# A change to a kernel

A Trainium2 kernel in Tile. Each change is traced through the code before it is run; then its result is given, and at the end why.

## The inputs

From the reference program:

~~~python
D_MODEL = 1024
BATCH = 1
SEQ = 256
DEPTH = 1
CHUNK = 64
Q_BLOCK = 128
HEAD_DIM = 64
D_MIX = D_MODEL
SB_HEADS = 8
SB_WIDTH = SB_HEADS * HEAD_DIM
RW_WIDTH = D_MIX - SB_WIDTH
RW_HEADS = RW_WIDTH // HEAD_DIM
DECAY_LORA = 64
AAA_LORA = 64
GATE_LORA = 128
RW_PROJ = 3 * RW_WIDTH + DECAY_LORA + AAA_LORA + GATE_LORA
PROJ_WIDTH = 3 * SB_WIDTH + RW_PROJ
D_FF = 2816
FFN_HALF = 0.5
RMS_EPS = 1e-6
LNX_EPS = 64e-5
GRID_W = 64
CTX_LEN = 256
EPS = 1e-6
N_HEADS = 8
HEAD_DIM_2 = D_MODEL // 16
QK_W = N_HEADS * 2 * HEAD_DIM_2
V_W = N_HEADS * 2 * HEAD_DIM_2
ATTN_SCALE = HEAD_DIM_2 ** -0.5
ROT_FREQS = HEAD_DIM_2 // 4
ROPE_BASE = 10000.0
LAMBDA_STD = 0.1
F_GROUPS = 4
F_GROUP_DIM = D_MODEL // 8
F_W = F_GROUPS * F_GROUP_DIM
Q_OFF = 0
K_OFF = Q_OFF + QK_W
V_OFF = K_OFF + QK_W
F_OFF = V_OFF + V_W
GA_OFF = F_OFF + F_W
GF_OFF = GA_OFF + D_MODEL
PROJ_W = GF_OFF + D_MODEL
N_GROUPS = 4
EXPERTS_PER_GROUP = 4
N_EXPERTS = N_GROUPS * EXPERTS_PER_GROUP
def setup_inputs(seed=0):
    out = dict(first_inputs(seed))
    for name, value in second_inputs(seed + 1).items():
        if name != "x":
            out[name + "_2"] = value
    return out
def setup_inputs(seed=0):
    import zlib
    import numpy as np
    out = dict(_drawn_inputs(seed))
    spreads = {}
    factors = {'sb_q_norm': 3.624,
     'sb_k_norm': 3.914,
     'rw_w2': 5.597,
     'rw_a0': 3.681,
     'rw_k_k': 4.615,
     'rw_k_a': 3.308,
     'rw_ln_w': 3.91,
     'rw_ln_b': 8.0,
     'norm_ffn2': 3.319,
     'b_mod_2': 3.524,
     'norm1_g_2': 8.0,
     'norm2_g_2': 6.545,
     'lam_q1_2': 64.0,
     'lam_k1_2': 64.0,
     'lam_q2_2': 5.192,
     'lam_k2_2': 4.702,
     'subln_g_2': 8.0,
     'b_router_group_2': 8.0,
     'b_router_expert_2': 8.0,
     'final_g_2': 8.106}
    for name, (base, spread) in spreads.items():
        noise = np.random.default_rng([zlib.crc32(name.encode()), seed]).standard_normal(out[name].shape)
        drawn = base * np.exp(spread * noise) if base else spread * noise
        out[name] = __import__('jax').numpy.asarray(drawn.astype(out[name].dtype))
    for name, factor in factors.items():
        out[name] = (out[name] * factor).astype(out[name].dtype)
    return out
~~~

## The kernel

This version passes the check below. Parts that the changes do not touch are left out, as marked.

~~~python
import itertools
import math
from contextlib import ExitStack
import numpy as np
import concourse.bass as bass
import concourse.tile as tile
from concourse import mybir
F32 = mybir.dt.float32
F32R = mybir.dt.float32r
I32 = mybir.dt.int32
AF = mybir.ActivationFunctionType
OP = mybir.AluOpType
# ... lines 13 to 17 left out
BIG = 1024.0
# ... lines 19 to 27 left out
def constants():
# ... lines 29 to 53 left out
    for nm, a in (("cn", np.cos(ang) / 16.0), ("sn", -np.sin(ang) / 16.0)):
        c[nm] = a.reshape(2, 128, 256).transpose(1, 0, 2).reshape(128, 512)
# ... lines 56 to 58 left out
    col = (np.arange(256) % 64).astype(np.float32)[:, None] * inv[None]
    cs = np.concatenate([np.cos(row), np.cos(row), np.cos(col), np.cos(col)], 1)
    sn = np.concatenate([-np.sin(row), np.sin(row), -np.sin(col), np.sin(col)], 1)
# ... lines 62 to 74 left out
CFG = dict(
    w={"c": 21.4, "z": 6.45, "t": 3.54, "x": 0.93, "u": 0.77, "p": 1.74, "q": 5.56, "e": 7, "a": 3.58,
       "v": 0.58, "o": 2.14, "g": 16.23, "m0": 0.93, "m": 4.02, "ss": 1.8, "prep": 20, "nt": 27.85, "c2": 1.01,
       "od": 1.94, "gp": 8.5, "gb": 1.04, "vx": 0.63, "vu": 0.93, "ot": 2.37, "lo": 0.49, "lm": 1.64,
       "xv": 0.31, "tf": 3.04},
    hp=100, hot={"r": 100, "c": 50, "w": 100, "a": 50},
    nm=17, m1=4,
    order=("sssssssssssssssssssssssssssssssssrrssssPrrrrrrrsrrrrrVrrrrrrrrrrrvvvvvvvvvvvvrvrvrvrvGarvrvvrvarrvrr"
           "rrrrrabbrrrrrrrbmCWrrrrmmaammabbbamaababbabrrmmambbrrarrmmarrbrampmbbpppaambmpppppaabbcwwwwbmwwwwbmw"
# ... lines 84 to 92 stand in the diff
def body(tc, I, out, dbg=None, stop=None, R=None):
    nc = tc.nc
    es = ExitStack()
    with es:
        try:
            _body(tc, nc, es, I, out, dbg or {}, stop, dict(CFG, **(R or {})))
        except Stop:
            pass
def _body(tc, nc, es, I, out, dbg, stop, R):
    pool = lambda name, bufs, **k: es.enter_context(tc.tile_pool(name=name, bufs=bufs, **k))
    cp = pool("cst", 1)
# ... lines 104 to 107 left out
    split = hs.enter_context(tc.tile_pool(name="split", bufs=1, reuse_waits="tile"))
    ph = ExitStack()
    es.enter_context(ph)
    PE, ACT, DVE, POOL = nc.tensor, nc.scalar, nc.vector, nc.gpsimd
    P = {"s": "", "tag": {"a": "s", "b": "s", "p": "r", "g": "r"}, "ps": 0, "n": 0, "n2": 0, "busy": False}
    gens, prio = {}, {}
    def phase(name):
        ph.close()
        P["pool"] = ph.enter_context(tc.tile_pool(name=name, bufs=1, reuse_waits="tile"))
        P["psum"] = ph.enter_context(tc.tile_pool(name="ps" + name, bufs=1, space=PSUM, reuse_waits="tile"))
# ... lines 118 to 120 left out
    def a4(name, dt=F32):
        return P["att"].tile([128, 1024], dt, name=name, tag="a4", bufs=R["att"]["4"])
    def a2(name, dt=F32):
        return P["att"].tile([128, 512], dt, name=name, tag="a2", bufs=R["att"]["2"])
    def alloc(kind, w, name, dt, tag=None):
        if kind == "2" and P.get("ffn2"):
            return a2(name, dt)
        t = (P["tag"].get(P["s"], P["s"]) if tag is None else tag) + kind
        if t not in P["b"]:
            t = kind
# ... lines 131 to 136 stand in the diff
        return alloc("1", 256, name, dt, tag)
    def sm(name, w=16):
        assert w <= 32
        return alloc("m", 32, name, F32, None)[:, :w]
    def pa(name):
        t = pp.tile([128, 512], F32, name=name, tag="A", bufs=4)
        return t
    def pc(name, t):
        t = P["psum"].tile([128, 1024], F32, name=name, tag=t, bufs=1)
# ... lines 146 to 150 left out
    def pc2(name, t=None):
        if t is None:
# ... lines 153 to 157 left out
        return [P["psum"].tile([128, 512], F32, name=name, tag=f"{t}{n}", bufs=1) for n in range(2)]
    def start(key, g, off=None):
        gens[key], prio[key] = g, None if off is None else tc.cur_priority + off
    def step(key, n=None):
        s0, p0 = P["s"], tc.cur_priority
        P["s"] = key
        if prio[key] is not None:
# ... lines 165 to 170 left out
    def f32(ap):
        return ap.bitcast(F32)
# ... lines 173 to 180 left out
    mm = PE.matmul
    def mm3(o, l, r, first, last):
        mm(o, l[0], r[0], start=first, stop=False)
        mm(o, l[0], r[1], start=False, stop=False)
        mm(o, l[1], r[0], start=False, stop=last)
    nraw = [0]
    def raw_tile():
        return st.tile([128, 2048], F32, name="raw", tag="raw", bufs=R["raw"])
# ... lines 189 to 191 left out
            raw = P["raw1"].tile([128, 2048], F32, name="rawa", tag="rawa", bufs=n[0])
# ... lines 193 to 200 left out
        raw = raw_tile()
# ... lines 202 to 206 left out
    def split_w(raw, i, sub=None, later=False):
        hi, lo = (split.tile([128, 1024], F32R, name=n, tag=n, bufs=R["hi"]) for n in ("hi", "lo"))
        r = raw[:, 1024 * i:1024 * i + 1024]
        with tc.high_priority(R["hp"] if P["ps"] else 1):
            ACT.activation(hi, r, AF.Copy)
            low = lambda: (sub or DVE).tensor_tensor(lo, r, f32(hi), op=OP.subtract)
            if not later:
                low()
        return hi, lo, low
    def picker(hl_, n):
        per = 1024 // n
        def w(k):
            s_ = slice(n * (k % per), n * (k % per) + n)
            return hl_[k // per][0][:, s_], hl_[k // per][1][:, s_]
        return w
    def chunk(src, nk, n):
        raw = load(src, nk, n)
        return picker([split_w(raw, i) for i in range(nk * n // 1024)], n)
    def cols(w, c0, n, k0=0, nk=8):
        return chunk(w[k0 * 128:(k0 + nk) * 128, c0:c0 + n], nk, n)
    def fm256(w, c0, h, l, nk=8, wk=None, ps=None):
        wk = wk() if wk else cols(w, c0, 256, 0, nk)
        ps = pa("pj") if ps is None else ps
        for f in range(2):
            for k in range(nk):
                wh, wl = wk(k)
# ... lines 233 to 238 stand in the diff
        P["busy"] = True
        wk = cols(w, c0, 256)
        ps = pa("pj")
        for f in range(2):
            for k in range(8):
                wh, wl = wk(k)
                s_ = slice(128 * f, 128 * f + 128)
                mm3(ps[:, 256 * f:256 * f + 256], (wh[:, s_], wl[:, s_]), (h(k), l(k)), k == 0, k == 7)
# ... lines 247 to 250 left out
    def proj_tm_steps(w, c0, h, l, ps):
        for kh in range(2):
# ... lines 253 to 255 left out
            wk = cols(w, c0, 512, 4 * kh, 4)
            for k in range(4):
                K = 4 * kh + k
                wh, wl = wk(k)
                for b in range(2):
                    s = slice(128 * b, 128 * b + 128)
                    mm(ps[b], h(K)[:, s], wh, start=K == 0, stop=False)
                    mm(ps[b], h(K)[:, s], wl, start=False, stop=False)
                    mm(ps[b], l(K)[:, s], wh, start=False, stop=K == 7)
# ... lines 265 to 298 left out
    def proj_tm(w, c0, h, l, ps, pre=None):
        for kh in range(2):
            wk = pre[kh]() if pre else cols(w, c0, 512, 4 * kh, 4)
            for k in range(4):
                K = 4 * kh + k
                wh, wl = wk(k)
# ... lines 305 to 310 left out
    def last3(wk, lh, ps, first, last):
        for b in range(len(ps)):
            for n in range(2):
                s_ = slice(512 * n, 512 * n + 512)
                for f in range(2):
                    wh, wl = wk(f)
                    mm3(ps[b][n], lh(f, b), (wh[:, s_], wl[:, s_]), first and f == 0, last and f == 1)
    def down256(w, j, lh, ps, first, last, by_block=False):
        wk = chunk(w[256 * j:256 * j + 256, :], 2, 1024)
# ... lines 320 to 322 left out
        for f, b in [(f, b) for f in range(2) for b in range(len(ps))]:
            wh, wl = wk(f)
            hh, ll = lh(f, b)
            for n in range(2):
                s_ = slice(512 * n, 512 * n + 512)
                mm(ps[b][n], hh, wh[:, s_], start=first and f == 0, stop=False)
                mm(ps[b][n], hh, wl[:, s_], start=False, stop=False)
            for n in range(2):
                s_ = slice(512 * n, 512 * n + 512)
                mm(ps[b][n], ll, wh[:, s_], start=False, stop=last and f == 1)
# ... lines 333 to 338 left out
    def run(g, n=None):
        k = 0
        while n is None or k < n:
# ... lines 342 to 347 left out
    c1 = cp.tile([128, CST1.shape[1]], F32, name="c1")
    vec = cp.tile([128, NV], F32, name="vec")
    C = lambda k: c1[:, OFF1[k][0]:OFF1[k][0] + OFF1[k][1]]
    V = lambda k, i=0, n=1: vec[:, VEC[k][0] + i:VEC[k][0] + i + n]
    x = []
    nc.sync.dma_start(vec, I["vecs"])
    for b in range(2):
        xb = cp.tile([128, D], F32, name=f"x{b}")
        nc.sync.dma_start(xb, I["x"][128 * b:128 * b + 128, :])
        x.append(xb)
    c1dma = lambda: nc.sync.dma_start(c1, I["cst1"])
    ones = cp.tile([128, 128], F32, name="ones")
    POOL.memset(ones, 1.0)
# ... lines 361 to 367 stand in the diff
    nones = cp.tile([128, 128], F32, name="nones")
    POOL.memset(nones, -1.0)
    tt = DVE.tensor_tensor
    top, bot = slice(0, 64), slice(64, 128)
    halves = (top, bot)
    def rsqrt(o, ss, scale, eps, n):
        ms = sm("ms", n)
        DVE.tensor_scalar(ms, ss, scale, eps, op0=OP.mult, op1=OP.add)
        POOL.tensor_tensor(o, ms, nhalf[:, :n], op=OP.pow)
    def mean_square(o, xb, scratch):
        ss, ms = sm("ss", 2), sm("ms", 1)
        for n in range(2):
            s_ = slice(512 * n, 512 * n + 512)
            ACT.activation(scratch[:, s_], xb[:, s_], AF.Square, scale=1.0 / 32, accum_out=ss[:, n:n + 1])
        POOL.tensor_scalar(ms, ss[:, 0:1], EPS, ss[:, 1:2], op0=OP.add, op1=OP.add)
        POOL.tensor_tensor(o, ms, nhalf[:, :1], op=OP.pow)
    def normed(xs, name):
        res, rss = [], []
        for b in range(2):
            xn, rs = t4(name), sm("rs", 1)
            mean_square(rs, xs[b], xn)
            res.append(xn)
            rss.append(rs)
        for b in range(2):
            for n in range(2):
# ... lines 393 to 410 stand in the diff
                PE.transpose(tslot(pss, k)[:, 128 * b:128 * b + 128], xn[b][:, 128 * k:128 * k + 128], ident)
        for k in range(8):
            src = tslot(pss, k)
            if bias is None:
                ACT.activation(h(k), src, AF.Copy, scale=sc(k))
                DVE.scalar_tensor_tensor(l(k), src, sc(k), f32(h(k)), op0=OP.mult, op1=OP.subtract)
            else:
                t = t1("tmod")
# ... lines 419 to 430 stand in the diff
        def square(b, n):
            ACT.activation(part(xn[b], n), part(xs[b], n), AF.Square, scale=1.0 / 32, accum_out=ss[b][:, n:n + 1])
        def rstd(b):
            ms = sm("ms", 1)
            POOL.tensor_scalar(ms, ss[b][:, 0:1], EPS, ss[b][:, 1:2], op0=OP.add, op1=OP.add)
            POOL.tensor_tensor(rs[b], ms, nhalf[:, :1], op=OP.pow)
        def scaled(b, n):
            DVE.tensor_scalar(part(xn[b], n), part(xs[b], n), rs[b], None, op0=OP.mult)
        def transposed(b):
            for k in range(8):
                PE.transpose(tslot(pss, k)[:, 128 * b:128 * b + 128], xn[b][:, 128 * k:128 * k + 128], ident)
        with tc.manual_schedule(engines={mybir.EngineType.Activation, mybir.EngineType.DVE, mybir.EngineType.Pool}):
            if evac is None:
                silu_c()
            raw, raw1 = load(src[0], nk, n, 2 if evac is None else 1), load(src[1], nk, n)
            ws = [None, None]
            for b in range(2):
                for m in range(2):
                    if evac:
                        evac(b, m)
                    if evac and (b, m) == R["f0"]:
                        ws[0] = split_w(raw, 0, None, True)
# ... lines 453 to 456 left out
            if ws[0] is None:
                ws[0] = split_w(raw, 0, None, True)
            ws[0][2]()
# ... lines 460 to 463 left out
            ts, lows = {}, []
            def low(k):
                if bias is None:
                    DVE.scalar_tensor_tensor(l(k), tslot(pss, k), sc(k), f32(h(k)), op0=OP.mult, op1=OP.subtract)
                else:
                    tt(l(k), ts[k], f32(h(k)), op=OP.subtract)
            for k in range(8):
                if k == fk:
                    ws[1] = split_w(raw, 1, POOL if R["fp"] else None)
                ps = tslot(pss, k)
                if bias is None:
                    ACT.activation(h(k), ps, AF.Copy, scale=sc(k))
                    low(k)
                else:
                    ts[k] = t1("tmod")
                    DVE.tensor_scalar(ts[k], ps, sc(k), bias(k), op0=OP.mult, op1=OP.add)
                    ACT.activation(h(k), ts[k], AF.Copy)
                    if k:
                        low(k - 1)
# ... lines 483 to 497 stand in the diff
        pend = None
        def down(j, hT, order=False):
            s_ = lambda f, b: slice(256 * f + 128 * b, 256 * f + 128 * b + 128)
            down256(wd, j, lambda f, b: (hT[0][:, s_(f, b)], hT[1][:, s_(f, b)]), acc, j == 0, j == nch - 1, order)
# ... lines 502 to 515 stand in the diff
            yield
        down(*pend, True)
        def add(b, n):
            o = xs[b][:, 512 * n:512 * n + 512]
            DVE.scalar_tensor_tensor(o, acc[b][n], 0.5, o, op0=OP.mult, op1=OP.add)
        M["evac"] = add
        yield
    SC = cp.tile([128, 8, 32], F32, name="SC")
    def silu_c():
        POOL.memset(SC, 0.0)
        for r, nm in ((0, "c"), (1, "cc")):
            ACT.activation(SC[:, :, r], V(nm, 0, 8), AF.Silu)
    modF = cp.tile([128, 3, 4, 4, 2], F32, name="modF")
    sh2p, sc2p, n2p = (cp.tile([128, 8], F32, name=n) for n in ("sh2p", "sc2p", "n2p"))
    mrow, mods, M = {}, {}, {}
    def mod_split(c):
        t = t2("brow")
        nc.sync.dma_start(t, bass.AP(tensor=I["brow"].tensor, offset=I["brow"].offset + 2048 * (c - 1),
                                     ap=[[512, 4], [0, 32], [1, 512]]))
        tt(t, t, mrow[c], op=OP.add)
        h_, l_ = t2("mh", F32R), t2("ml", F32R)
        split2(h_, l_, t)
# ... lines 538 to 547 left out
    def mod_bcast(hl_, j):
        pg, q = pa("gbp"), slice(32 * j, 32 * j + 1)
# ... lines 550 to 552 left out
    w2i = I["w_in_2"]
    col = lambda t: (lambda k: t[:, k:k + 1])
# ... lines 555 to 571 left out
    def modulation():
        mrs = [cp.tile([128, 512], F32, name=f"modr{i}") for i in range(2)]
        for c in range(3):
            mr = mrs[c % 2]
            for kh in range(2):
                ps = pa("modp")
                for k in range(4 * kh, 4 * kh + 4):
                    wm = loaded.pop((c, k), None)
                    if wm is None:
                        todo.remove((c, k))
                        raw = st.tile([128, 2048], F32, name="raw", tag="raw", bufs=R["raw"])
# ... lines 583 to 600 left out
            if c == 0:
                for r, p in ((0, ""), (1, "c")):
                    modv(p + "sh1", 0, r)
                    modv(p + "sc1", 1, r, "g1n")
            yield
        modv("sh2", 3, 0)
        modv("sc2", 4, 0, "g2n")
        yield
# ... lines 609 to 615 stand in the diff
            ss = sm("ssc", 1)
            ACT.activation(K4[b], K4[2 + b], AF.Square, accum_out=ss)
            rsqrt(rs[:, b:b + 1], ss, 1.0 / D, EPS, 1)
            DVE.tensor_scalar(K4[2 + b], K4[2 + b], rs[:, b:b + 1], None, op0=OP.mult)
        yield wait("c")
        for kp in range(4):
# ... lines 622 to 627 left out
            for kk in range(2):
                k = 2 * kp + kk
                t = t1("tmod")
                DVE.tensor_scalar(t, ps[:, 256 * kk:256 * kk + 256], mods["csc1"][:, k:k + 1], mods["csh1"][:, k:k + 1],
                                  op0=OP.mult, op1=OP.add)
                ACT.activation(h(k), t, AF.Copy)
                tt(l(k), t, f32(h(k)), op=OP.subtract)
            yield 0.5
        yield wait("c2")
        for i in range(4):
            ps = yield from fm256_steps(w2i, 1024 + 256 * i, h, l)
# ... lines 639 to 645 stand in the diff
            ACT.activation(K4[2 + b][:, 512 * n:512 * n + 512], ps[b], AF.Copy)
    start("m", modulation())
    KcT, Vc = K4[0:2], K4[2:4]
    phase("ffn")
    gain = lambda k: (lambda i: V(k, i))
    pre = lead(x, [I[n][:, 0:256] for n in ("ffn1_gate", "ffn1_up")], 8, 256, gain("n1"), fk=2)
    for i, _ in enumerate(swiglu(x, gain("n1"), I["ffn1_gate"], I["ffn1_up"], I["ffn1_down"], pre)):
# ... lines 653 to 659 stand in the diff
    psq = {c: fm256(I["w_in"], c, M["hT"], M["lT"], 8, w) for c, w in zip(FIRST, (w0, w1))}
    phase("mid")
    win = I["w_in"]
    v16 = lambda t, i: t[:, 512 * i:512 * i + 512].rearrange("p (n t) -> p n t", t=64)
    v8 = lambda t: t.rearrange("p (n t) -> p n t", t=128)
    h8 = lambda t: t.rearrange("p (h v) -> p h v", h=8)
    bc = lambda t: t[:, :, None].to_broadcast([128, 8, 64])
    c32 = lambda t: t.rearrange("p (n t) -> p n t", t=32)
    omu = cp.tile([128, 14], F32, name="omu")
    DVE.tensor_scalar(omu, V("mu", 0, 14), -1.0, 1.0, op0=OP.mult, op1=OP.add)
    def shift_mix(ps, xo, mu0):
        uom = [(ps[:, 256 * j:256 * j + 256], xo[:, 256 * j:256 * j + 256], mu0 + j) for j in range(2)]
        for u, o, m in uom:
            ACT.activation(o, u, AF.Copy, scale=omu[:, m:m + 1])
# ... lines 674 to 677 left out
    def win256(c):
        return psq[c] if c in psq else (yield from fm256_steps(win, c, M["hT"], M["lT"]))
    def proj4(c0, mu0, name, xo=None):
        xo = xo or t4(name)
        for i in range(2):
            ps = yield from win256(c0 + 256 * i)
            shift_mix(ps, xo[:, 512 * i:512 * i + 512], mu0 + 2 * i)
        M[name] = xo
        done()
    def rwkv():
        hT, lT = M["hT"], M["lT"]
        w2a = t2("w2a")
        nc.sync.dma_start(w2a[0:64], I["rw_w2"])
        nc.sync.dma_start(w2a[64:128], I["rw_a2"])
        xW = t2("xW")
        ps = yield from win256(3072)
# ... lines 694 to 701 left out
        sw, av = t4("sw"), t4("av")
# ... lines 703 to 722 left out
        for i in range(2):
            ps = pa("ssp")
            s_ = slice(512 * i, 512 * i + 512)
# ... lines 726 to 731 left out
        DVE.tensor_tensor_scan(cs, E1, sw, 0.0, op0=OP.mult, op1=OP.add)
        tt(sw, cs, sw, op=OP.subtract)
        ACT.activation(sq, sq, AF.Ln)
        ACT.activation(sq, sq, AF.Exp, scale=-0.5)
        ACT.activation(sw, sw, AF.Exp, scale=-KAP)
        ACT.activation(E1, cs, AF.Exp, scale=-KAP)
        ACT.activation(cs, cs, AF.Exp, scale=KAP)
        E2, E3 = cs, sw
        tt(kk, kk, sq, op=OP.mult)
# ... lines 741 to 746 left out
        tt(kf, kf, xK, op=OP.mult)
        tt(av, kk, av, op=OP.mult)
# ... lines 749 to 812 left out
        ps = pa("zp")
# ... lines 814 to 817 left out
        ps = pa("tp")
# ... lines 819 to 821 left out
        tt(T2, Tm, ps, op=OP.add)
# ... lines 823 to 870 left out
        for c in range(4):
# ... lines 872 to 882 left out
            pu = pa("pu")
# ... lines 884 to 892 left out
            if c < 3:
# ... lines 894 to 900 left out
                if c:
                    SP = t1("SP")
                    e1 = e1v[:, :, c:c + 1].to_broadcast([128, 4, 64])
# ... lines 904 to 936 left out
            DVE.scalar_tensor_tensor(kf[:, s], xR[:, s], V("rk", j), kf[:, s], op0=OP.mult, op1=OP.mult)
# ... lines 938 to 1030 left out
    def sb_attention():
        hT, lT = M["hT"], M["lT"]
        qk = []
        for c0 in (0, 512):
# ... lines 1035 to 1043 left out
        vs = t4("vs")
# ... lines 1045 to 1047 left out
        for q in qk:
            sq = t4("sq")
            ACT.activation(sq, q, AF.Square)
            for i in range(2):
                ps = pa("ssp")
                s_ = slice(512 * i, 512 * i + 512)
# ... lines 1054 to 1060 left out
        for q, sq, gain, scale in zip(qk, sqs, ("sbq", "sbk"), (0.125, 1.0)):
# ... lines 1062 to 1071 left out
        (qT, kT), vs, osb = M["sb"]
# ... lines 1073 to 1129 left out
    def rows_tm(w, h, l, ps, js=range(4)):
# ... lines 1131 to 1133 left out
    def rows_steps(w, h, l, ps, js):
        for j in js:
# ... lines 1136 to 1138 left out
            wk = chunk(w[256 * j:256 * j + 256, :], 2, 1024)
            for b in range(2):
                for n in range(2):
                    s_ = slice(512 * n, 512 * n + 512)
                    for f in range(2):
                        wh, wl = wk(f)
                        hl = [t(2 * j + f)[:, 128 * b:128 * b + 128] for t in (h, l)]
# ... lines 1146 to 1148 left out
    def mix_out():
        acc = M["acc"] = [None, None]
        for grp in range(2):
# ... lines 1152 to 1169 left out
            if grp == 0:
                for k in range(4):
                    for b in range(2):
                        s_, sc = pss[b][:, 128 * k:128 * k + 128], V("sbo", k)
# ... lines 1174 to 1181 left out
            yield from rows_steps(I["w_out"], kv(h), kv(l), acc, range(2 * grp, 2 * grp + 2))
    P["ps"] = 1
    P["free"] = ["C", "D"]
    def mod_steps():
        yield wait("m0")
        for _ in range(R["nm"]):
# ... lines 1188 to 1203 left out
    phase("blk")
    att = ExitStack()
    es.enter_context(att)
    P["att"] = att.enter_context(tc.tile_pool(name="att", bufs=1, side="right", reuse_waits="tile"))
    P["ffn2"] = True
    for i, _ in enumerate(swiglu(x, lambda k: V("n2", k), I["ffn2_gate"], I["ffn2_up"], I["ffn2_down"])):
        if i == 0:
            run(context_values(1))
        if i > 1 and i % 2 and todo:
# ... lines 1213 to 1219 stand in the diff
    run(gens["m"])
    lams = t1("lams")[0:1]
    nc.sync.dma_start(lams, I["lams"])
    l2 = sm("l2", 2)[0:1]
    lv = lams.rearrange("p (a b d) -> p a b d", a=2, b=2)
    lpp = t1("lpp")[0:1, 0:128].rearrange("p (a d) -> p a d", a=2)
    tt(lpp, lv[:, :, 0, :], lv[:, :, 1, :], op=OP.mult)
    DVE.tensor_reduce(l2, lpp, axis=AX.X, op=OP.add)
    ACT.activation(l2, l2, AF.Exp)
    nl = sm("nl", 1)[0:1]
    tt(nl, l2[:, 1:2], l2[:, 0:1], op=OP.subtract)
    DVE.tensor_scalar(nl, nl, LAM_INIT, None, op0=OP.subtract)
    ps = pa("nlp")
    mm(ps[:, 0:1], ones[0:1, :], nl, start=True, stop=True)
    nlam = cp.tile([128, 1], F32, name="nlam")
    DVE.tensor_copy(nlam, ps[:, 0:1])
    cA, cB = t4("cA"), a2("cB")
    nc.sync.dma_start(cA, I["cst2"][:, 0:1024])
    nc.sync.dma_start(cB, I["cst2"][:, 1024:1536])
# ... lines 1239 to 1248 left out
        tt(o, o, t, op=OP.add)
    QT, KlT, Vl = [], [], []
    def qk_proj(c0, dst, scale, w0=None):
        pend = None
        def tr(ro):
            q = a4("qk2T")
            for jj in range(2):
# ... lines 1256 to 1260 left out
                ACT.activation(q[:, 512 * jj:512 * jj + 512], pt, AF.Copy, scale=scale)
            dst.append(q)
        for n in range(2):
            ps = pc2("qkp")
            yield from proj_tm(w2i, c0 + 512 * n, hT, lT, ps, None if n else w0)
# ... lines 1266 to 1275 left out
    def v_proj():
        Vl.extend([a4("Vl") for _ in range(2)])
        for n in range(2):
            ps = pc2("vlp")
            yield from proj_tm(w2i, 2048 + 512 * n, hT, lT, ps)
            for b in range(2):
                ACT.activation(Vl[b][:, 512 * n:512 * n + 512], ps[b], AF.Copy)
    gk, gq = qk_proj(1024, KlT, 1.0, w0), qk_proj(0, QT, 0.125)
    gv = v_proj()
    run(gk, 5)
    run(gq, 1)
    run(gk)
    run(gq, 4)
# ... lines 1289 to 1295 stand in the diff
    def side_bank():
        side_n[0] += 1
        return P["psum"].tile([128, 512], F32, name="pj", tag=f"D{side_n[0] % 2}", bufs=1)
    sub = sm("sub", 1)
    DVE.tensor_scalar(sub, V("subln"), 1.0 - LAM_INIT, None, op0=OP.mult)
    sq8, ss8, aT_ = t1("sq8")[:, 0:128], [sm("ss8", 8) for _ in range(2)], []
    def attention():
        pav = {}
        def front(h, qb):
            p, ss = [], sm("sse", 2)
            sc = [pa("scp") for _ in range(2)]
            for n, kT in enumerate((KcT, KlT)):
                for ps, half in zip(sc, halves):
                    mm(ps[:, 256 * n:256 * n + 256], tl(QT, h)[half, 128 * qb:128 * qb + 128], tl(kT, h)[half],
                       start=True, stop=True)
            for i, ps in enumerate(sc):
                mx = sm("mx", 1)
                DVE.tensor_reduce(mx, ps, axis=AX.X, op=OP.max, negate=True)
                e = a2("pe")
                ACT.activation(e, ps, AF.Exp, bias=mx, accum_out=ss[:, i:i + 1])
                p.append(e)
            rc, cf = sm("rc", 2), sm("cf", 1)
            DVE.reciprocal(rc, ss)
# ... lines 1319 to 1321 left out
        def back(h, qb, a, rc):
# ... lines 1323 to 1326 left out
            pt = pa("aT")
            for kb in range(4):
                PE.transpose(pt[:, 128 * kb:128 * kb + 128], a[:, 128 * kb:128 * kb + 128], ident)
            aT = a2("aT")
            ACT.activation(aT, pt, AF.Copy)
            hv = slice(128 * (h % 4), 128 * (h % 4) + 128)
            for kb in range(4):
                mm(pav[qb][:, hv], aT[:, 128 * kb:128 * kb + 128], vsrc(kb, h), start=kb == 0, stop=kb == 3)
            o = heads[qb][:, 128 * h:128 * h + 128]
            DVE.tensor_scalar(o, pav[qb][:, hv], rc[:, 0:1], None, op0=OP.mult)
            ACT.activation(sq8, o, AF.Square, accum_out=ss8[qb][:, h:h + 1])
        def norm(n):
            for b in range(2):
                rs = sm("rs8", 4)
                rsqrt(rs, ss8[b][:, 4 * n:4 * n + 4], 1.0 / 128, EPS, 4)
                hv = heads[b][:, 512 * n:512 * n + 512].rearrange("p (h d) -> p h d", h=4)
                tt(hv, hv, rs[:, :, None].to_broadcast([128, 4, 128]), op=OP.mult)
        def turn(n):
            ps = [side_bank() for _ in range(2)]
            for b in range(2):
                for k in range(4):
                    o = 256 * (k // 2) + 128 * b
                    PE.transpose(ps[k % 2][:, o:o + 128], heads[b][:, 512 * n + 128 * k:512 * n + 128 * k + 128], ident)
            h_, l_ = t4("aTh", F32R), t4("aTl", F32R)
            for k in range(4):
                src, o = ps[k % 2][:, 256 * (k // 2):256 * (k // 2) + 256], slice(256 * k, 256 * k + 256)
                ACT.activation(h_[:, o], src, AF.Copy, scale=sub)
                DVE.scalar_tensor_tensor(l_[:, o], src, sub, f32(h_[:, o]), op0=OP.mult, op1=OP.subtract)
            aT_.append((h_, l_))
        prev = None
        for h in range(8):
            for qb in range(2):
                cur = (h, qb) + front(h, qb)
# ... lines 1360 to 1368 left out
        back(*prev)
        norm(1)
        for i in (2, 3):
            gate_a(i)
        turn(1)
    rows = lambda n: bass.AP(tensor=I[n].tensor, offset=I[n].offset, ap=[[0, 128], [1, I[n].shape[1]]])
# ... lines 1375 to 1381 stand in the diff
            ACT.activation(fT[:, 512 * i:512 * i + 512], fm256(w2i, 3072 + 256 * i, hT, lT, ps=side_bank()), AF.Copy)
            yield
        AB = [t4("AB") for _ in range(2)]
        for b in range(2):
            for gg in range(2):
                ps = pa("fft")
# ... lines 1388 to 1391 left out
                ACT.activation(AB[b][:, 512 * gg:512 * gg + 512], ps, AF.Copy)
            yield
        for gg in range(2):
# ... lines 1395 to 1402 left out
            s_ = slice(512 * gg, 512 * gg + 512)
            split2(foh[:, s_], fol[:, s_], ps)
            yield
        fo = (lambda k: foh[:, 256 * k:256 * k + 256]), (lambda k: fol[:, 256 * k:256 * k + 256])
        for i in range(4):
            sg = t2("sg")
            ACT.activation(sg, fm256(w2i, 4608 + 256 * i, hT, lT, ps=side_bank()), AF.Tanh, scale=0.5)
            yield
            pF = fm256(I["w_four_out_2"], 256 * i, fo[0], fo[1], 4, ps=side_bank())
            gated(yF[i // 2][:, 512 * (i % 2):512 * (i % 2) + 512], sg, pF)
# ... lines 1413 to 1422 left out
    def router():
        nc.sync.dma_start(wr[:, :, 0:4], I["w_router_group_2"].rearrange("(k p) n -> p k n", p=128))
        nc.sync.dma_start(wr[:, :, 4:20], I["w_router_expert_2"].rearrange("(k p) n -> p k n", p=128))
        nc.sync.dma_start(rbias, rows("rb"))
        nc.sync.dma_start(n2p.rearrange("p (h j) -> p h j", h=2),
                          bass.AP(tensor=I["n2row"].tensor, offset=I["n2row"].offset, ap=[[4, 128], [512, 2], [1, 4]]))
        DVE.tensor_copy(ltr[:, 0:128], C("lt"))
        DVE.tensor_copy(ltr[:, 128:256], ones)
        shw, shs = t1("shw")[:, 0:160].rearrange("p (k n) -> p k n", k=8), sm("shs", 20)
        b8 = lambda t: t[:, :, None].to_broadcast([128, 8, 20])
        tt(shw, wr, b8(sh2), op=OP.mult)
        DVE.tensor_reduce(shs, shw.rearrange("p k n -> p n k"), axis=AX.X, op=OP.add)
        tt(wr, wr, b8(sc2), op=OP.mult)
        ps = pa("rbp")
# ... lines 1437 to 1439 left out
    for i in itertools.count():
# ... lines 1441 to 1445 left out
        if i == R["mi"]:
            mhl = [mod_split(c) for c in (1, 2)]
            onesr = t1("onesr", F32R)[:, 0:128]
            ACT.activation(onesr, ones, AF.Copy)
    run(gf_)
    att.close()
    P["raw1"] = es.enter_context(tc.tile_pool(name="raw1", bufs=1, side="right", reuse_waits="tile"))
    g1b, g2b = K4[1], K4[3]
    part = lambda t, n: t[:, 512 * n:512 * n + 512]
    for n in range(2):
# ... lines 1456 to 1462 stand in the diff
        ya = t2("ya")
        gated(ya, sga[i // 2][:, s_], pA)
        tt(ya, ya, yF[i // 2][:, s_], op=OP.add)
        for f in range(2):
            k, yf = 2 * i + f, ya[:, 256 * f:256 * f + 256]
            ACT.activation(yh(k), yf, AF.Copy, scale=0.5)
            DVE.scalar_tensor_tensor(yl(k), yf, 0.5, f32(yh(k)), op0=OP.mult, op1=OP.subtract)
    acc = [pc2("acc") for _ in range(2)]
    rows_tm(I["w_out_2"], yh, yl, acc)
    L, rsx = cp.tile([128, 2, 20], F32, name="L"), cp.tile([128, 2], F32, name="rsx")
    xnh, xnl, xT = H[0:2], H[2:4], [t4("xT") for _ in range(2)]
# ... lines 1474 to 1476 left out
    def x_add(b):
        ss, ms = sm("ss", 2), sm("ms", 1)
# ... lines 1479 to 1483 left out
        POOL.tensor_scalar(ms, ss[:, 0:1], EPS, ss[:, 1:2], op0=OP.add, op1=OP.add)
        POOL.tensor_tensor(rsx[:, b:b + 1], ms, nhalf[:, :1], op=OP.pow)
# ... lines 1486 to 1508 left out
    rk, sel = cp.tile([128, 2, 5, 4], F32, name="rk"), cp.tile([128, 2, 4], F32, name="sel")
    m16 = cp.tile([128, 2, 16], F32R, name="m16")
    by4 = lambda t: t.rearrange("p b (g e) -> p b g e", g=4)
# ... lines 1512 to 1517 left out
        tt(gt, vj, vi, op=OP.is_gt)
        tt(eq, vj, vi, op=OP.is_equal)
        tt(eq, eq, tri, op=OP.mult)
        tt(gt, gt, eq, op=OP.add)
# ... lines 1522 to 1538 left out
    P["raw2"] = hs.enter_context(tc.tile_pool(name="raw2", bufs=1, reuse_waits="tile"))
    mp = phase("moe")
    def s3(name, n=4):
        return sm(name, 2 * n).rearrange("p (b n) -> p b n", b=2)
    b4 = lambda t, n=4: t[:, :, None].to_broadcast([128, 2, n])
    g4 = lambda t: t[:, :, :, None].to_broadcast([128, 2, 4, 4])
    e4 = lambda t: t[:, :, None, :].to_broadcast([128, 2, 4, 4])
    big = lambda name, dt=F32: mp.tile([128, 2, 16], dt, name=name, tag=name, bufs=1)
    pr = pa("rank")
    mm(pr[:, 0:16], ltr[:, 0:128], m16[:, 0, :], start=True, stop=True)
    mm(pr[:, 16:32], ltr[:, 128:256], m16[:, 0, :], start=True, stop=False)
    mm(pr[:, 16:32], ltr[:, 0:128], m16[:, 1, :], start=False, stop=True)
    oh = [alloc("oh", 1024, "oh", F32R, "") for _ in range(2)]
    def one_hot(b, e0, n):
        tt(oh[b].rearrange("p (e s) -> p e s", e=16)[:, e0:e0 + n],
           C("iota")[:, None, 0:64].to_broadcast([128, n, 64]),
           pr[:, 16 * b + e0:16 * b + e0 + n, None].to_broadcast([128, n, 64]), op=OP.is_equal)
    for b in range(2):
# ... lines 1557 to 1607 stand in the diff
    novi = mp.tile([1, 1], I32, name="novi", tag="novi", bufs=1)
    xe, hps, yaccs, hTs, backs = {}, {}, {}, {}, {}
    experts = (I["w_exp_gate_2"], I["w_exp_up_2"], I["w_exp_down_2"])
    def gather(p):
        t = alloc("xe", 2048, "xe", F32, "")
        for u in range(2):
            xe[p + u] = lambda k, u=u: t[:, 256 * k + 128 * u:256 * k + 128 * u + 128]
        for k in range(8):
            if k % 2 == 0:
                ps = pa("gat")
            o, s_ = ps[:, 256 * (k % 2):256 * (k % 2) + 256], slice(128 * k, 128 * k + 128)
            for i, w in enumerate((xnh, xnl)):
                for b in range(2):
                    mm(o, w[b][:, s_], oh[b][:, 128 * p:128 * p + 256], start=i + b == 0, stop=i + b == 2)
# ... lines 1622 to 1624 left out
    def places():
        ps = pa("gsl")
        for p in range(8):
            o = ps[:, 4 * p:4 * p + 4].rearrange("p (h i) -> p h i", h=2)
            for b in range(2):
                mm(o, oh[b][:, 128 * p:128 * p + 128], ghl[:, b, :, 2 * (p % 2):2 * (p % 2) + 2], start=b == 0, stop=b == 1)
        v = ps[:, 0:32].rearrange("p (q h i) -> p q h i", h=2, i=2)
        for u, s_ in enumerate(halves):
            DVE.tensor_copy(gsl[s_], v[s_, :, 0, u])
            tt(gsl[s_], gsl[s_], v[s_, :, 1, u], op=OP.add)
        DVE.tensor_reduce(ovs, ov, axis=AX.X, op=OP.add)
# ... lines 1636 to 1641 left out
        ps = pa("oht")
# ... lines 1643 to 1654 left out
        for h, raw in enumerate(raws):
# ... lines 1656 to 1659 left out
        ps = pa("pg")
# ... lines 1661 to 1664 left out
        ps = pa("pu")
# ... lines 1666 to 1668 left out
        ps = pa("eT")
# ... lines 1670 to 1697 left out
    def overflow():
# ... lines 1699 to 1703 left out
        with tc.If(nov > 0):
            e_ = mybir.EngineType
            with tc.manual_schedule(engines={e_.PE, e_.DVE, e_.Activation, e_.Pool, e_.SP}):
                for b in range(2):
                    t, xT = t4("yf"), t4("yh")
# ... lines 1709 to 1715 left out
                    for e in range(16):
                        hp = part(t4("hp"), 0)
                        for i in range(2):
                            ps = pa("pg")
# ... lines 1720 to 1723 left out
                            if i:
                                DVE.scalar_tensor_tensor(hp, ps, gov[:, b, e:e + 1], hp, op0=OP.mult, op1=OP.mult)
                            else:
                                ACT.activation(hp, ps, AF.Silu)
                        hT = hidden_T(hp, part(t4("hT"), 0))
                        for f in range(4):
                            raw = some(experts[2][e][256 * (f // 2):256 * (f // 2) + 256], 2, f % 2, 1)
                            for n in range(2):
                                mm(acc[n], hT[:, 128 * f:128 * f + 128], part(raw, n), start=e + f == 0, stop=e == 15 and f == 3)
                    t = t4("yf")
                    for n in range(2):
# ... lines 1735 to 1740 stand in the diff
        for p in range(8):
            gate(p)
            if p:
                down(p - 1)
                add = scatter(p - 1)
            else:
# ... lines 1747 to 1753 left out
            hTs[p] = hidden_T(hps[p], alloc("h", 512, "hT", F32, ""))
# ... lines 1755 to 1759 left out
    xn, sq = [t4("xn") for _ in range(2)], t4("sq")
    rs, ss = [sm("rs", 1) for _ in range(2)], [sm("ss", 2) for _ in range(2)]
    for n in range(2):
        for b in range(2):
            ACT.activation(part(sq, n), part(x[b], n), AF.Square, scale=1.0 / 32, accum_out=ss[b][:, n:n + 1])
            if not (b and n):
                tt(part(xn[b], n), part(x[b], n), part(fg, n), op=OP.mult)
    for b in range(2):
        ms = sm("ms", 1)
        POOL.tensor_scalar(ms, ss[b][:, 0:1], EPS, ss[b][:, 1:2], op0=OP.add, op1=OP.add)
        POOL.tensor_tensor(rs[b], ms, nhalf[:, :1], op=OP.pow)
# ... lines 1771 to 1818 left out
~~~

## The check

Each version is built for the chip and then run in the instruction-level simulator with its race detector on. The run must end, and the outputs must be finite and agree with the reference within bounds. A version can fail by a data race, a semaphore race, a deadlock, NaN or inf, wrong values, a read of memory that it has not written, or a refusal by the build. The simulator fills memory that was never written with NaN and refuses most reads of bytes that still belong to an earlier tile. Tile gives a tile its slot at its first write; tiles of one tag take their slots in the order in which the code first writes them, while other ready work may be reordered; a deadlock over slots is found when the kernel is built. The race detector takes semaphore waits and drains, with what follows from them, as order. Queue order serves between TensorE's matmuls and transposes, except in the row-tile case below; on another engine it does not order a compute instruction's write after an earlier compute instruction's read, whatever the distance. It also counts as data races, when nothing orders them, two engines on one PSUM bank and 32-partition quadrant, reads included; two matmuls from different row tiles of one tiling mode into one bank and quadrant; and two Pool instructions in which different Q7 cores both read or both write the same 16 partitions, the cores being counted from each operand's start partition. A wait on an engine's compute instruction covers its earlier compute instructions. Most reads of SBUF or PSUM bytes last written under another tensor's name are refused, padding included.

## Change 1, to the kernel above

~~~diff
--- before.py
+++ after.py
@@ -84,9 +84,9 @@
            "wwwmmmmccwwwwrrmmcccwwCwWmmcrrccccrrmccrrrrrcmmcmmccrgggrmmrrrmcrrccccrrgrrccrrcmrrrrcmcgwrrcGcrrrcr"
            "ccrcrcgrmccrcccgccccwwccccccccccccwwwwwwwwwwwwwwwwwww"),
     raw=4, hi=3, fp=1, f0=(1, 0), mi=13, ri=5, hn=(9, 11),
-    ffn={"4": 16, "2": 11, "1": 2, "m": 12},
+    ffn={"4": 16, "2": 11, "1": 6, "m": 12},
     mid={"r4": 9, "r2": 6, "r1": 7, "rm": 16, "v4": 3, "s4": 6, "sm": 6, "gm": 4, "m2": 2, "mm": 2, "pm": 4, "cm": 4, "c1": 2},
-    blk={"4": 9, "2": 5, "1": 7, "m": 25}, att={"4": 6, "2": 9},
+    blk={"8": 2, "4": 5, "2": 5, "1": 7, "m": 25}, att={"4": 6, "2": 9},
     moe={"4": 4, "xe": 2, "oh": 2, "h": 3, "1": 2, "m": 16}, raws=(5, 4, 4))
 class Stop(Exception):
     pass
@@ -131,6 +131,8 @@
         return P["pool"].tile([128, w], dt, name=name, tag="k" + t, bufs=P["b"][t])
     def t4(name, dt=F32, tag=None):
         return alloc("4", 1024, name, dt, tag)
+    def t8(name, dt=F32):
+        return alloc("8", 2048, name, dt, "")
     def t2(name, dt=F32, tag=None):
         return alloc("2", 512, name, dt, tag)
     def t1(name, dt=F32, tag=None):
@@ -233,6 +235,19 @@
                 s_ = slice(128 * f, 128 * f + 128)
                 mm3(ps[:, 256 * f:256 * f + 256], (wh[:, s_], wl[:, s_]), (h(k), l(k)), k == 0, k == nk - 1)
         return ps
+    def fm128s(w, c0, hl2, wk=None):
+        wk = wk() if wk else cols(w, c0, 256, 0, 8)
+        for f in range(2):
+            ps, s_ = pa("pj"), slice(128 * f, 128 * f + 128)
+            for k in range(8):
+                wh, wl = wk(k)
+                high = lambda: mm(ps, wh[:, s_], hl2(k), start=k == 0, stop=k == 7)
+                if k < 7:
+                    high()
+                mm(ps[:, 0:256], wl[:, s_], hl2.h(k), start=False, stop=False)
+                if k == 7:
+                    high()
+            yield ps[:, 0:256], ps[:, 256:512]
     def fm256_steps(w, c0, h, l):
         while P["busy"]:
             yield True
@@ -361,7 +376,8 @@
     ident = cp.tile([128, 128], F32, name="ident")
     POOL.affine_select(out=ident, in_=ones, pattern=[[1, 128]], compare_op=OP.is_equal, fill=0.0, base=0,
                        channel_multiplier=-1)
-    H = [cp.tile([128, 1024], F32R, name=f"H{i}") for i in range(4)]
+    H8 = cp.tile([128, 4096], F32R, name="H")
+    H = [H8[:, 1024 * i:1024 * i + 1024] for i in range(4)]
     K4 = [cp.tile([128, 1024], F32, name=f"K{i}") for i in range(4)]
     nhalf = cp.tile([128, 32], F32, name="nhalf")
     POOL.memset(nhalf, -0.5)
@@ -393,18 +409,23 @@
                 s_ = slice(512 * n, 512 * n + 512)
                 DVE.tensor_scalar(res[b][:, s_], xs[b][:, s_], rss[b], None, op0=OP.mult)
         return res
+    def both(ts):
+        n = 8 // len(ts)
+        vs = [t.rearrange("p (s k n) -> p s k n", s=2, n=256) for t in ts]
+        return lambda k: vs[k // n][:, :, k % n]
     def hl(name, tag=None):
         if tag == "H":
-            h, l = H[0:2], H[2:4]
+            h, l, hl2 = H[0:2], H[2:4], both([H8])
         else:
-            h = [t4(name + "h", F32R, tag) for _ in range(2)]
-            l = [t4(name + "l", F32R, tag) for _ in range(2)]
+            ts = [t8(name, F32R) for _ in range(2)]
+            (h, l), hl2 = zip(*[(t[:, 0:1024], t[:, 1024:2048]) for t in ts]), both(ts)
         v = lambda ts: (lambda k: ts[k // 4][:, 256 * (k % 4):256 * (k % 4) + 256])
-        return v(h), v(l)
+        hl2.h, hl2.l = v(h), v(l)
+        return hl2.h, hl2.l, hl2
     def tslot(pss, k):
         return pss[(0, 2, 1, 3)[k % 4]][:, 256 * (k // 4):256 * (k // 4) + 256]
     def trans_split(xn, sc, bias, name, tag=None):
-        h, l = hl(name, tag)
+        h, l, hl2 = hl(name, tag)
         pss = pc2("trp") + pc2("trp")
         for b in range(2):
             for k in range(8):
@@ -419,12 +440,12 @@
                 DVE.tensor_scalar(t, src, sc(k), bias(k), op0=OP.mult, op1=OP.add)
                 ACT.activation(h(k), t, AF.Copy)
                 tt(l(k), t, f32(h(k)), op=OP.subtract)
-        return h, l
+        return h, l, hl2
     def split2(dh, dl, src):
         ACT.activation(dh, src, AF.Copy)
         tt(dl, src, f32(dh), op=OP.subtract)
     def lead(xs, src, nk, n, sc, bias=None, evac=None, fk=0):
-        h, l = hl("", "H")
+        h, l, hl2 = hl("", "H")
         xn, rs = [t4("xn") for _ in range(2)], [sm("rs", 1) for _ in range(2)]
         pss, ss = pc2("trp") + pc2("trp"), [sm("ss", 2) for _ in range(2)]
         part = lambda t, n: t[:, 512 * n:512 * n + 512]
@@ -483,15 +504,15 @@
             if bias is not None:
                 low(7)
             ws1 = split_w(raw1, 0)
-        return h, l, lambda: picker(ws, n), lambda: picker([ws1, split_w(raw1, 1)], n)
+        return h, l, hl2, lambda: picker(ws, n), lambda: picker([ws1, split_w(raw1, 1)], n)
     def swiglu(xs, g, wg, wu, wd, pre=None):
         if pre:
-            h, l, w0, w1 = pre
+            h, l, hl2, w0, w1 = pre
             yield
         else:
             xn = normed(xs, "xn")
             yield
-            h, l = trans_split(xn, g, None, "hT")
+            h, l, hl2 = trans_split(xn, g, None, "hT")
             w0 = w1 = None
         acc = [pc2("acc") for _ in range(2)]
         nch = FF // 256
@@ -502,14 +523,21 @@
         for j in range(nch):
             if j == 2 and c1dma:
                 c1dma()
-            pg = fm256(wg, 256 * j, h, l, 8, w0)
-            pu = fm256(wu, 256 * j, h, l, 8, w1)
-            w0 = w1 = None
             hp = t2("hp")
             hT = (t2("hTh", F32R), t2("hTl", F32R))
-            ACT.activation(hp, pg, AF.Silu)
-            tt(hp, hp, pu, op=OP.mult)
-            split2(hT[0], hT[1], hp)
+            sides = slice(0, 256), slice(256, 512)
+            for s_, (a, b) in zip(sides, fm128s(wg, 256 * j, hl2, w0)):
+                t = t1("gs")
+                ACT.activation(t, a, AF.Copy)
+                tt(t, t, b, op=OP.add)
+                ACT.activation(hp[:, s_], t, AF.Silu)
+            for s_, (a, b) in zip(sides, fm128s(wu, 256 * j, hl2, w1)):
+                t, o = t1("us"), hp[:, s_]
+                ACT.activation(t, a, AF.Copy)
+                tt(t, t, b, op=OP.add)
+                tt(o, o, t, op=OP.mult)
+                split2(hT[0][:, s_], hT[1][:, s_], o)
+            w0 = w1 = None
             if pend:
                 down(*pend)
             pend = (j, hT)
@@ -609,7 +637,7 @@
     def context_steps():
         while M.get("h", 0) < 7 or M.get("bkt", 0) < 2 or "csc1" not in mods:
             yield True
-        h, l = hl("", "H")
+        h, l, hl2 = hl("", "H")
         rs = sm("rsc", 2)
         for b in range(2):
             nc.gpsimd.dma_start(K4[2 + b], I["ctx_2"][128 * b:128 * b + 128, :])
@@ -639,7 +667,7 @@
             ACT.activation(K4[i // 2][:, 512 * (i % 2):512 * (i % 2) + 512], ps, AF.Copy)
         yield from context_values(0)
     def context_values(n):
-        h, l = hl("", "H")
+        h, l, _ = hl("", "H")
         ps = [pa("vcp") for _ in range(2)]
         yield from proj_tm_steps(w2i, 2048 + 512 * n, h, l, ps)
         for b in range(2):
@@ -653,7 +681,7 @@
         if i > 1 and i % 2 and len(loaded) < R["m1"]:
             mod_load()
     FIRST = (0, 256)
-    M["hT"], M["lT"], w0, w1 = lead(x, [I["w_in"][:, c:c + 256] for c in FIRST], 8, 256, gain("nm"), None, M["evac"])
+    M["hT"], M["lT"], M["hl"], w0, w1 = lead(x, [I["w_in"][:, c:c + 256] for c in FIRST], 8, 256, gain("nm"), None, M["evac"])
     for b in range(2):
         dump(f"x1_{b}", x[b])
     run(gens["m"], R["m1"])
@@ -1213,7 +1241,7 @@
             mod_load()
     P["ffn2"] = False
     sc1, sh1 = mods["sc1"], mods["sh1"]
-    hT, lT, *w0 = lead(x, [w2i[512 * i:512 * i + 512, 1024:1536] for i in range(2)], 4, 512, col(sc1), col(sh1), M["evac"])
+    hT, lT, hl2, *w0 = lead(x, [w2i[512 * i:512 * i + 512, 1024:1536] for i in range(2)], 4, 512, col(sc1), col(sh1), M["evac"])
     M.clear()
     for b in range(2):
         dump(f"x3_{b}", x[b])
@@ -1289,7 +1317,8 @@
     run(gv, 1)
     run(gq)
     run(gv)
-    heads = [t4("heads") for _ in range(2)]
+    two = lambda t: [t[:, 0:1024], t[:, 1024:2048]]
+    heads = two(t8("heads"))
     tl = lambda t, h: t[h // 4][:, 256 * (h % 4):256 * (h % 4) + 256]
     vsrc = lambda kb, h: (Vc[kb] if kb < 2 else Vl[kb - 2])[:, 128 * h:128 * h + 128]
     side_n = [0]
@@ -1375,7 +1404,7 @@
     gated = lambda o, t, v: DVE.scalar_tensor_tensor(o, t, 1.0, v, op0=OP.add, op1=OP.mult)
     foh, fol = t4("foh", F32R), t4("fol", F32R)
     sga = [t4("sga") for _ in range(2)]
-    yF = [t4("yF") for _ in range(2)]
+    yF = two(t8("yF"))
     def fourier():
         fT = t4("fT")
         for i in range(2):
@@ -1456,7 +1485,7 @@
         ACT.activation(part(g1b, n), mod_bcast(mhl[0], n), AF.Copy)
         ACT.activation(part(g2b, n), mod_bcast(mhl[1], 2 + n), AF.Copy)
     aTh, aTl = (lambda k, n=n: aT_[k // 4][n][:, 256 * (k % 4):256 * (k % 4) + 256] for n in range(2))
-    yh, yl = hl("y2", "H")
+    yh, yl, _ = hl("y2", "H")
     for i in range(4):
         pA = fm256(I["w_attn_out_2"], 256 * i, aTh, aTl)
         s_ = slice(512 * (i % 2), 512 * (i % 2) + 512)
@@ -1557,51 +1586,6 @@
         one_hot(b, 0, 4)
     pr16 = big("pr16")
     DVE.tensor_copy(pr16, pr[:, 0:32].rearrange("p (b n) -> p b n", b=2))
-    pt_ = POOL.tensor_tensor
-    def fold(v, name, op, r=None):
-        a, r = sm(name + "a", 4), sm(name + "f", 2) if r is None else r
-        av = a.rearrange("p (b n) -> p b n", b=2)
-        pt_(av, v[:, :, 0:2], v[:, :, 2:4], op=op)
-        pt_(r[:, :, None], av[:, :, 0:1], av[:, :, 1:2], op=op)
-        return r
-    def chosen(v, name):
-        a, r = big(name + "a"), s3(name)
-        a = by4(a)
-        pt_(a, v, g4(sel), op=OP.mult)
-        pt_(a[:, :, 0:2], a[:, :, 0:2], a[:, :, 2:4], op=OP.add)
-        pt_(r, a[:, :, 0], a[:, :, 1], op=OP.add)
-        return r
-    gl = L[:, :, 0:4]
-    leg, rke = chosen(by4(L[:, :, 4:20]), "leg"), chosen(rk[:, :, 1:5], "rke")
-    e1_, e2_ = s3("e1"), s3("e2")
-    for i, e in enumerate((e1_, e2_)):
-        POOL.tensor_scalar(e, rke, float(i), None, op0=OP.is_equal)
-    ed, tg, td = sm("ed", 10), s3("tg"), s3("td")
-    ex, dd = ed[:, 0:8].rearrange("p (b n) -> p b n", b=2), ed[:, 8:10]
-    pt_(tg, gl, sel, op=OP.mult)
-    gm = fold(tg, "gm", OP.add)
-    pt_(td, e2_, e1_, op=OP.subtract)
-    pt_(td, td, leg, op=OP.mult)
-    fold(td, "d", OP.add, dd)
-    pt_(ex, gl, b4(gm), op=OP.subtract)
-    ACT.activation(ed, ed, AF.Exp)
-    wg = fold(ex, "wg", OP.add)
-    den = sm("den", 2)
-    POOL.tensor_scalar(den, dd, 1.0, None, op0=OP.add)
-    pt_(den, den, wg, op=OP.mult)
-    DVE.reciprocal(den, den)
-    pt_(dd, dd, den, op=OP.mult)
-    gates, g2_ = s3("gates"), s3("g2")
-    pt_(gates, e1_, b4(den), op=OP.mult)
-    pt_(g2_, e2_, b4(dd), op=OP.mult)
-    pt_(gates, gates, g2_, op=OP.add)
-    ghl = mp.tile([128, 2, 2, 4], F32R, name="ghl", tag="ghl", bufs=1)
-    POOL.tensor_copy(ghl[:, :, 0], gates)
-    pt_(ghl[:, :, 1], gates, f32(ghl[:, :, 0]), op=OP.subtract)
-    gov, ov, ovs = big("gov"), big("ov"), sm("ovs", 2)
-    POOL.tensor_scalar(ov, pr16, 64.0 - BIG, None, op0=OP.is_ge)
-    pt_(ov, ov, f32(m16), op=OP.mult)
-    pt_(by4(gov), by4(ov), e4(gates), op=OP.mult)
     fg = K4[2]
     nc.gpsimd.dma_start(fg, bass.AP(tensor=I["final_g_2"].tensor, offset=I["final_g_2"].offset, ap=[[0, 128], [1, D]]))
     gsl = sm("gsl", 8)
@@ -1735,6 +1719,51 @@
                         tt(part(t, n), acc[n], part(g2b, n), op=OP.mult)
                         tt(part(x[b], n), part(x[b], n), part(t, n), op=OP.add)
     gather(0)
+    pt_ = POOL.tensor_tensor
+    def fold(v, name, op, r=None):
+        a, r = sm(name + "a", 4), sm(name + "f", 2) if r is None else r
+        av = a.rearrange("p (b n) -> p b n", b=2)
+        pt_(av, v[:, :, 0:2], v[:, :, 2:4], op=op)
+        pt_(r[:, :, None], av[:, :, 0:1], av[:, :, 1:2], op=op)
+        return r
+    def chosen(v, name):
+        a, r = big(name + "a"), s3(name)
+        a = by4(a)
+        pt_(a, v, g4(sel), op=OP.mult)
+        pt_(a[:, :, 0:2], a[:, :, 0:2], a[:, :, 2:4], op=OP.add)
+        pt_(r, a[:, :, 0], a[:, :, 1], op=OP.add)
+        return r
+    gl = L[:, :, 0:4]
+    leg, rke = chosen(by4(L[:, :, 4:20]), "leg"), chosen(rk[:, :, 1:5], "rke")
+    e1_, e2_ = s3("e1"), s3("e2")
+    for i, e in enumerate((e1_, e2_)):
+        POOL.tensor_scalar(e, rke, float(i), None, op0=OP.is_equal)
+    ed, tg, td = sm("ed", 10), s3("tg"), s3("td")
+    ex, dd = ed[:, 0:8].rearrange("p (b n) -> p b n", b=2), ed[:, 8:10]
+    pt_(tg, gl, sel, op=OP.mult)
+    gm = fold(tg, "gm", OP.add)
+    pt_(td, e2_, e1_, op=OP.subtract)
+    pt_(td, td, leg, op=OP.mult)
+    fold(td, "d", OP.add, dd)
+    pt_(ex, gl, b4(gm), op=OP.subtract)
+    ACT.activation(ed, ed, AF.Exp)
+    wg = fold(ex, "wg", OP.add)
+    den = sm("den", 2)
+    POOL.tensor_scalar(den, dd, 1.0, None, op0=OP.add)
+    pt_(den, den, wg, op=OP.mult)
+    DVE.reciprocal(den, den)
+    pt_(dd, dd, den, op=OP.mult)
+    gates, g2_ = s3("gates"), s3("g2")
+    pt_(gates, e1_, b4(den), op=OP.mult)
+    pt_(g2_, e2_, b4(dd), op=OP.mult)
+    pt_(gates, gates, g2_, op=OP.add)
+    ghl = mp.tile([128, 2, 2, 4], F32R, name="ghl", tag="ghl", bufs=1)
+    POOL.tensor_copy(ghl[:, :, 0], gates)
+    pt_(ghl[:, :, 1], gates, f32(ghl[:, :, 0]), op=OP.subtract)
+    gov, ov, ovs = big("gov"), big("ov"), sm("ovs", 2)
+    POOL.tensor_scalar(ov, pr16, 64.0 - BIG, None, op0=OP.is_ge)
+    pt_(ov, ov, f32(m16), op=OP.mult)
+    pt_(by4(gov), by4(ov), e4(gates), op=OP.mult)
     route.__exit__(None, None, None)
     with tc.manual_schedule(engines={mybir.EngineType.PE}):
         add = None
~~~

### Trace

1. Hunks in the diff's order.
   - CFG: ffn tag "1" goes 2→6. blk tag "4" goes 9→5, and blk gains "8": 2.
   - `t8`: a [128, 2048] tile of tag "k8".
   - `fm128s`: one bank of tag "A" per 128 output rows, with 512-wide matmuls over h and l.
   - `H8`: one 4096-wide tile in place of four, with `H` as its slices.
   - `both` and `hl`: a third result `hl2`; the untagged case now uses two t8 tiles.
   - `trans_split`, `lead`, `swiglu`: carry `hl2`. The swiglu body copies one half out of PSUM and adds the other.
   - `context_steps`, `context_values`, the two `lead` calls and the `yh, yl` line: unpack one more value.
   - `heads` and `yF`: each becomes two halves of one t8 tile.
   - Gates block: moved from before `fg` to after `gather(0)`.

2. `fm128s`, f=0. At k=0, `high()` writes ps[:, 0:512] with start=True: columns 0:256 get wh·h and columns 256:512 get wh·l. Then wl·h(0) adds onto 0:256. At k=3 the same pair runs with start=False. At k=7 the wl product comes first and `high()` closes with stop=True over all 512 columns. The only start covers the whole 2 KiB bank first, so no later start clears bits of an open group. The sum a+b is wh·h + wl·h + wh·l, the same three products as `mm3`. An output of 512 fp32 is exactly one bank.

3. Does `hl2(k)` name the right bytes? For H8, n=8 and the view is s=2, k=8, n=256. At k=5, s=0 starts at 1280, and H[1] at 256·1 is also 1024+256=1280. s=1 starts at 2048+1280, which is H[3] at 256. For two t8 tiles, n=4: k=5 takes tile 1, column 256, and 1024+256 for l, matching `t[:, 0:1024], t[:, 1024:2048]`. The partition step stays one row. All bytes are written by the `h(k)` and `l(k)` writes of `lead` or `trans_split` before use, under the same tile's name. The indices agree.

4. Operands in swiglu: `ACT.activation(t, a, AF.Copy)` moves one PSUM half to SBUF, then `tt(t, t, b)` has a single PSUM input, which VectorE allows (the Trainium skill's PSUM page permits at most one). ACT reading `a` and DVE reading `b` share a bank, but the DVE instruction needs t from the ACT one, so they are ordered. The next side uses another `pa` tile, hence another bank. `hp` is filled in halves 0:256 and 256:512, both before `o*t`.

5. Order of the weight pickers: the zip over `fm128s(wg, ..., w0)` is run first and `w0 = w1 = None` only after both loops. The generator's `wk` is evaluated when the first item is drawn. The second zip likewise sees w1. zip draws from `sides` first and stops when that is exhausted, after both generator items have been consumed, so no bank write is skipped.

6. Tag "1" in ffn: t is live for a copy, an add and one consumer, so 6 slots cover two "gs" and two "us". Space: ffn comes to about 64+22+6+1.5 = 93.5 KiB. The entries of `mid` already add up to 18·4 + 8·2 + 9·1 + 40·0.125 = 102 KiB of the same kind of tiles, so ffn is likely not the peak. blk's bytes stay equal: 9·4 = 36 KiB, and 2·8+5·4 = 36 KiB.

7. Tag "8" in blk: swiglu takes two tiles for hT/lT, released when its last gate and up matmuls end. After it, `heads` takes one and `yF` one. Two slots serve four tiles in turn; this tag closes.

8. Tag "4" in blk, now 5 slots. Who lives there after the ffn? Among others `cA`, `foh`, `fol`, `sga[0]`, `sga[1]`, `fT`, two `AB`, and from `turn(n)` the pair `h_, l_ = t4("aTh", F32R), t4("aTl", F32R)`, twice. Could a prefix tag divert some? `alloc` falls back to kind "4" when the prefixed tag is absent, and blk lists only "8", "4", "2", "1", "m". `P["ffn2"]` diverts kind "2" alone. So all of these are k4.

9. Lifetimes at the end of attention. The closing code is `norm(1)`, `gate_a(2)`, `gate_a(3)`, `turn(1)`. The body of `gate_a` is left out, but the output loop reads `sga[i // 2][:, s_]` in `gated(ya, sga[i // 2][:, s_], pA)`, so both sga tiles hold data until i=1 and i=3. In that loop `pA = fm256(I["w_attn_out_2"], 256 * i, aTh, aTl)` runs k=0..7 with `aT_[k // 4][n]`: at i=0 it already needs all four tiles, and at i=3 it reads all four again.

10. Count just before i=0 can finish: aTh/aTl of turn(0) = 2, aTh/aTl of turn(1) = 2, sga = 2, total 6. Slots: 5. Even if cA, foh, fol, fT and AB are all released, the sixth tile, `l_` of turn(1), has no slot. A slot would come from sga[0], after `gated` of i=1, or from an aT tile, after i=3. Both need pA of i=0 first, and its k=4 matmuls read `l_` of turn(1). That is a cycle.

11. Does the old count support this reading? Before, yF 2 + sga 2 + aT 4 = 8 of 9 slots. In turn(1) the two `heads` tiles were also in k4; `h_` could take the ninth slot and `l_` one that the transposes of `heads` free. It fits. The change took 4 tiles out (heads, yF) and 4 slots out, yet the heads' slots had been lent to turn(1)'s pair. Now they sit in tag "8", which `turn` does not use.

12. Could sga[1] be written later than turn(1), easing the count? `gate_a(2)` and `gate_a(3)` are issued before `turn(1)`, and tiles of a tag are first written in code order. Even a late sga[1] leaves sga[0] and four aT tiles, and the code order rules the delay out.

13. Gates block: `L`, `sel`, `rk`, `m16` and `pr16` are written before it. Outside the block itself, `ov`, `gov`, `ovs` and `ghl` are read only inside `places` and `overflow`, which are closures; their calls are not printed. `fg`, `gsl` and `novi` do not use the moved names. The moved block reads `pr16`, which is copied from `pr` beforehand, and not `pr`, so `gather(0)` taking another "A" bank is harmless to it. Nothing here fails in the printed lines.

14. Weighing: the new 512-wide matmuls, the views and the PSUM reads hold. The k4 shortage of six live tiles in five slots holds on every schedule, and the build should find it while allocating slots. The forecast is a deadlock over slots in blk, at the second turn's `l_` at the latest.

Verdict before the run: it deadlocks (chance of passing: 5 in 100).

### Result

The version deadlocked.

~~~text
DeadlockException: Deadlock detected!
Tile aTl_8063 (needed by I-8065, InstTensorScalarPtr from kernel.py::1383) is waiting for a slot of tag 'k4' of pool 'blk' (bufs=5); all of that tag's slots are held by aTh_7526, aTh_8062, aTl_7527, sga_6659, sga_6660.
Tile hi_8164 (needed by I-8166, InstActivation from kernel.py::213) is waiting for a slot of tag 'hi' (without tag= or offset=, a tile's tag is its name) of pool 'split' (bufs=3); all of that tag's slots are held by hi_8094, hi_8098, hi_8160.
Tile raw_8394 (needed by I-8395, InstDMACopy from kernel.py::207) is waiting for a slot of tag 'raw' (without tag= or offset=, a tile's tag is its name) of pool 'stage' (bufs=4); all of that tag's slots are held by raw_8158, raw_8224, raw_8290, raw_8360.
Tile rawa_8847 (needed by I-8848, InstDMACopy from kernel.py::200) is waiting for a slot of tag 'rawa' (without tag= or offset=, a tile's tag is its name) of pool 'raw1' (bufs=5); all of that tag's slots are held by rawa_8726, rawa_8728, rawa_8730, rawa_8732, rawa_8779.
If the tiles on a line above must be live at the same time, raise bufs= for their tag or give some of them another tag.
  line 1844, in kernel: with _tile.TileContext(nc) as tc:
~~~

## Trying a fix

Steps 9 to 11 found it: aTl_8063 waits on k4's five slots, held by aTh_7526, aTl_7527, aTh_8062, sga_6659 and sga_6660. Turn(1)'s pair must leave k4; its last transposes release a k8 slot from heads, costing no space.

~~~diff
--- before.py
+++ after.py
@@ -1377,5 +1377,5 @@
                     o = 256 * (k // 2) + 128 * b
                     PE.transpose(ps[k % 2][:, o:o + 128], heads[b][:, 512 * n + 128 * k:512 * n + 128 * k + 128], ident)
-            h_, l_ = t4("aTh", F32R), t4("aTl", F32R)
+            h_, l_ = two(t8("aTh", F32R)) if n else (t4("aTh", F32R), t4("aTl", F32R))
             for k in range(4):
                 src, o = ps[k % 2][:, 256 * (k // 2):256 * (k // 2) + 256], slice(256 * k, 256 * k + 256)
~~~

In k4 only turn(0)'s pair and two sga tiles stay: four in five slots. In k8 heads, yF and turn(1)'s pair share two slots; all transposes of heads precede the pair's first write and do not need it, so no cycle follows. Pool sizes stay equal. Left are a read of heads in a left-out line, a later shortage for xT, and a fault in the moved gates block that the deadlock hid. Chance of passing: 77 in 100.

The patched version passed the check.

The pass confirms that moving turn(1)'s pair to k8 cures the shortage, and, on the simulator only and not on a chip, that the moved gates block holds. The wide matmuls stay; the pair's `h_` now waits for all the transposes of `heads`. A sixth k4 slot is another place, at 4 KiB per partition, untested. That no left-out line reads `heads` later was a guess.

## Why change 1 failed

The deciding rule, which the message's last advice states, is that tiles live at the same time need a slot each. With nine `k4` slots the two `yF` tiles, the two `sga` tiles, the first pair and the two `heads` tiles left one for `h_`, and the transposes of `heads` freed one for `l_`. The waits on the other tags are likely later weight work queued behind this one.

On a chip. The build stops while the instructions are being ordered, so no program exists and nothing reaches a chip.

The trace in hindsight. The forecast was right, and by the real cause. Step 10 decided it, and step 11's account of the nine old slots recounts correctly.

Step 6 is false in a detail: "40·0.125" should be 36·0.125, since rm 16, sm 6, gm 4, mm 2, pm 4 and cm 4 make 36, so the mid sum is 101.5 KiB rather than "102 KiB".

Steps 9 and 12 leaned on `gate_a`, whose body is left out; the message settles that both sga tiles were held. The "Even a late sga[1]" of step 12 proves nothing, since sga[0] and four aT tiles make five, which five slots hold; only its code-order argument rules that case out. Step 13 stayed open on unprinted calls; the patched version keeps that block moved and passes.

To carry over. When a change moves tiles to a new tag and cuts the old tag's `bufs`, check which later tiles used to reuse the moved tiles' slots, and recount the tiles live together at each later allocation of the old tag.
